# A change to a kernel

A Trainium2 kernel in Tile. Each change is traced through the code before it is run; then its result is given, and at the end why.

## The inputs

From the reference program:

~~~python
D_MODEL = 1024
BATCH = 1
SEQ = 1024
DEPTH = 2
N_META = 16
Q_BLOCK = 128
ROPE_THETA = 10000.0
EPS = 1e-6
MLA_NOPE_DIM = 128
MLA_ROPE_DIM = 64
MLA_V_DIM = 128
MLA_QK_DIM = MLA_NOPE_DIM + MLA_ROPE_DIM
MLA_HEADS = (D_MODEL // 2) // MLA_V_DIM
MLA_Q_RANK = D_MODEL // 4
MLA_KV_RANK = D_MODEL // 8
DIFF_HEAD_DIM = 64
DIFF_V_DIM = 2 * DIFF_HEAD_DIM
DIFF_HEADS = (D_MODEL // 2) // DIFF_V_DIM
MLA_OUT = MLA_HEADS * MLA_V_DIM
DIFF_OUT = DIFF_HEADS * DIFF_V_DIM
MIX_WIDTH = MLA_OUT + DIFF_OUT
IN_SIZES = (MLA_Q_RANK, MLA_KV_RANK, MLA_ROPE_DIM,
            DIFF_HEADS * 2 * DIFF_HEAD_DIM, DIFF_HEADS * 2 * DIFF_HEAD_DIM, DIFF_OUT)
IN_WIDTH = sum(IN_SIZES)
D_FF = -(-8 * D_MODEL // (3 * 256)) * 256
kernel_name = 'hymba_mla_diffattn_swiglu'
_drawn_inputs = setup_inputs
def setup_inputs(seed: int = 0) -> dict:
    key = jax.random.key(seed)
    ks = jax.random.split(key, 24)
    f32 = jnp.float32
    def w(k, shape, fan_in):
        return jax.random.normal(k, shape, f32) * (fan_in ** -0.5)
    def gain(k, shape):
        return 1.0 + 0.02 * jax.random.normal(k, shape, f32)
    return {
        'x': jax.random.normal(ks[0], (BATCH, SEQ, D_MODEL), f32),
        'meta_tokens': jax.random.normal(ks[1], (N_META, D_MODEL), f32),
        'attn_norm': gain(ks[2], (DEPTH, D_MODEL)),
        'w_in': w(ks[3], (DEPTH, D_MODEL, IN_WIDTH), D_MODEL),
        'mla_q_a_norm': gain(ks[4], (DEPTH, MLA_Q_RANK)),
        'w_q_up': w(ks[5], (DEPTH, MLA_Q_RANK, MLA_HEADS * MLA_QK_DIM), MLA_Q_RANK),
        'mla_kv_a_norm': gain(ks[6], (DEPTH, MLA_KV_RANK)),
        'w_kv_up': w(ks[7], (DEPTH, MLA_KV_RANK, MLA_HEADS * (MLA_NOPE_DIM + MLA_V_DIM)), MLA_KV_RANK),
        'mla_q_norm': gain(ks[8], (DEPTH, MLA_QK_DIM)),
        'mla_k_norm': gain(ks[9], (DEPTH, MLA_QK_DIM)),
        'diff_q_norm': gain(ks[10], (DEPTH, DIFF_HEAD_DIM)),
        'diff_k_norm': gain(ks[11], (DEPTH, DIFF_HEAD_DIM)),
        'lambda_q1': 0.1 * jax.random.normal(ks[12], (DEPTH, DIFF_HEAD_DIM), f32),
        'lambda_k1': 0.1 * jax.random.normal(ks[13], (DEPTH, DIFF_HEAD_DIM), f32),
        'lambda_q2': 0.1 * jax.random.normal(ks[14], (DEPTH, DIFF_HEAD_DIM), f32),
        'lambda_k2': 0.1 * jax.random.normal(ks[15], (DEPTH, DIFF_HEAD_DIM), f32),
        'diff_subln': gain(ks[16], (DEPTH, DIFF_V_DIM)),
        'w_o': w(ks[17], (DEPTH, MIX_WIDTH, D_MODEL), MIX_WIDTH),
        'ffn_norm': gain(ks[18], (DEPTH, D_MODEL)),
        'w_gate_up': w(ks[19], (DEPTH, D_MODEL, 2 * D_FF), D_MODEL),
        'w_down': w(ks[20], (DEPTH, D_FF, D_MODEL), D_FF),
    }
def setup_inputs(seed=0):
    import zlib
    import numpy as np
    out = dict(_drawn_inputs(seed))
    spreads = {}
    factors = {'mla_q_a_norm': 8.0,
     'mla_kv_a_norm': 8.0,
     'mla_q_norm': 8.0,
     'mla_k_norm': 8.0,
     'diff_q_norm': 3.907,
     'diff_k_norm': 4.256,
     'diff_subln': 3.709,
     'ffn_norm': 3.155}
    for name, (base, spread) in spreads.items():
        noise = np.random.default_rng([zlib.crc32(name.encode()), seed]).standard_normal(out[name].shape)
        drawn = base * np.exp(spread * noise) if base else spread * noise
        out[name] = __import__('jax').numpy.asarray(drawn.astype(out[name].dtype))
    for name, factor in factors.items():
        out[name] = (out[name] * factor).astype(out[name].dtype)
    return out
~~~

## The kernel

This version passes the check below. Parts that the changes do not touch are left out, as marked.

~~~python
import math
from contextlib import ExitStack
import concourse.bass as bass
import concourse.tile as tile
from concourse import mybir
from concourse._compat import with_exitstack
F32 = mybir.dt.float32
F32R = mybir.dt.float32r
BF16 = mybir.dt.bfloat16
I32 = mybir.dt.int32
AF = mybir.ActivationFunctionType
ALU = mybir.AluOpType
AX = mybir.AxisListType
PSUM = bass.MemoryType.PSUM
P = 128
D = 1024
NC = D // P
DEPTH = 2
SEQ = 1024
NMETA = 16
T = SEQ + NMETA
# ... lines 22 to 24 left out
HD = 64
NOPE = 128
QRANK = 256
KVRANK = 128
# ... lines 29 to 39 left out
WB = 7
CHAIN = -1000
RAWB = 3
# ... lines 43 to 55 left out
DRB = 4
# ... lines 57 to 64 left out
LATE = 3000
# ... lines 66 to 156 left out
class PoolW:
    def __init__(self, rec, cm, name, bufs):
        self.rec, self.cm, self.name, self.bufs = rec, cm, name, bufs
# ... lines 160 to 164 left out
    def tile(self, shape, dtype, tag=None, name=None, bufs=None):
        return self.rec.tile(self.pool, self.name, self.bufs, shape, dtype, tag=tag, name=name, bufs=bufs)
class Recorder:
# ... lines 168 to 173 left out
        self.ops, self.tiles, self.bias = [], {}, 0
# ... lines 175 to 178 left out
    def engine(self, eng):
        rec = self
# ... lines 181 to 184 left out
    def tile(self, pool, pname, pbufs, shape, dtype, tag=None, name=None, bufs=None):
        kw = {"name": name}
        if tag is not None:
            kw["tag"] = tag
        if bufs is not None:
            kw["bufs"] = bufs
        t = pool.tile(shape, dtype, **kw)
        key = (pname, tag or name)
        self.tiles[t.tensor.name] = {"key": key, "bufs": bufs or pbufs, "acc": [], "seq": None, "psum": bass.MemoryType.PSUM in str(t.space).upper()}
        return t
# ... lines 195 to 239 left out
    def cost(eng, name, outs, ins, kw):
# ... lines 241 to 245 left out
        if eng == "tensor":
# ... lines 247 to 251 left out
            if d.endswith("float32"):
                return max(130, 1.75 * n) + (190 if ins[0].shape[0] < 32 < n else 0), 200
            return 60, 200
        if eng == "scalar":
# ... lines 256 to 258 left out
            c += 93 * sum(1 for k in ("bias", "scale") if hasattr(kw.get(k), "ap"))
# ... lines 260 to 262 left out
        if eng == "vector":
# ... lines 264 to 268 left out
            ptr = sum(1 for a in ins[1:] if name.startswith(("tensor_scalar", "scalar_tensor")) and a.shape[-1] == 1)
            return 62 + (0.52 if fast else 1.04) * n + 68 * min(ptr, 1), 150
        if eng == "gpsimd":
# ... lines 272 to 275 left out
            if name == "tensor_scalar":
                return 150 + 0.84 * n + (93 if ins[1:] and ins[1].shape[-1] == 1 else 0), 150
# ... lines 278 to 280 left out
    def transfer(args, kw):
        o = kw["out"] if "out" in kw else args[0]
        b = 1
        for s in o.shape:
            b *= s
        return b * 4 / (360.0 if o.shape[-1] >= 128 else 180.0 if o.shape[-1] >= 64 else 90.0 if o.shape[-1] >= 32 else 9.0)
    def plan(self, bias):
# ... lines 288 to 290 left out
        for nm, t in self.tiles.items():
            if t.get("all"):
                if t["seq"] is None:
                    by_tag.setdefault(t["key"], []).append(nm)
                else:
                    held[t["key"]] = held.get(t["key"], 0) + 1
        seq = {nm: k for q in by_tag.values() for k, nm in enumerate(q)}
# ... lines 298 to 301 left out
        prio = [o.prio + bias.get(o.cls, 0) for o in ops]
# ... lines 303 to 306 left out
        free, port = dict(self.free), dict(self.port)
        dma_free, load = self.dma_free, self.load
        order, got = [], set()
        def try_alloc(i):
            for nm in ops[i].allocs:
# ... lines 312 to 319 left out
                ready[i] = max(ready[i], st["free"].pop(0))
# ... lines 321 to 333 left out
        for i, o in enumerate(ops):
# ... lines 335 to 337 left out
        while done < len(ops):
# ... lines 339 to 371 left out
            order.append((t, o, end, lat0))
# ... lines 373 to 381 left out
            for nm, n in o.names:
                u = users.get(nm)
                if u:
                    u[1] = max(u[1], end + lat0)
                    u[0] -= n
                    if u[0] == 0:
                        k = self.tiles[nm]["key"]
                        if k in state:
                            state[k]["free"].append(u[1])
                            kick(k)
        return max(free.values()), order, (free, port, dma_free, load)
    def flush(self):
        for o in self.ops:
            for p in o.preds.values():
                p.succ.append(o)
            two = {"tensor", "scalar"} <= {p.eng for p in o.preds.values()}
            o.pre = {"vector": 100 if two else 25, "scalar": 40, "gpsimd": 15, "tensor": 40 if o.name == "transpose" else 0}.get(o.eng, 0)
# ... lines 399 to 418 left out
def trunk_kernel(ctx: ExitStack, tc: tile.TileContext, x, meta_tokens, attn_norm, w_in, qa_norm, w_q_up,
                 kva_norm, w_kv_up, mq_norm, mk_norm, dq_norm, dk_norm, lq1, lk1, lq2, lk2, subln, w_o,
                 ffn_norm, w_gu, w_down, rope, out):
    nc = tc.nc
    rec = Recorder(nc, lambda a: isinstance(a, bass.AP))
    A, V, G, PE = rec.engine("scalar"), rec.engine("vector"), rec.engine("gpsimd"), rec.engine("tensor")
    dma = rec.engine("sync").dma_start
    def pool(name, bufs=1, space=None, side=None):
# ... lines 427 to 431 left out
        return PoolW(rec, tc.tile_pool(name=name, bufs=bufs, **kw), name, bufs)
# ... lines 433 to 436 left out
    G.affine_select(out=maskf, in_=maskf, pattern=[[-1, P]], compare_op=ALU.not_equal, fill=1.0,
                    base=0, channel_multiplier=1)
    identr = const.tile([P, P], F32R, name="ident")
    G.tensor_copy(identr, maskf)
    ident = r32(identr)
# ... lines 442 to 444 left out
    G.affine_select(out=maskf, in_=maskf, pattern=[[-1, P]], compare_op=ALU.is_ge, fill=NEG,
                    base=0, channel_multiplier=1)
    maskb = const.tile([P, P], BF16, name="maskb")
    G.tensor_copy(maskb, maskf)
    ones = const.tile([P, 2], F32, name="ones")
    G.memset(ones, 1.0)
    def col(name, src, n):
        t = const.tile([P, n], F32, name=name)
        dma(out=t, in_=src.rearrange("(c p) -> p c", p=P))
        return t
    def acopy(o, i, scale=None):
        if scale is None:
            A.activation(o, i, AF.Copy)
        else:
            A.activation(o, i, AF.Copy, scale=scale)
    def split(hi, lo, src, scale=None, eng=A):
        if eng is G:
            G.tensor_scalar(hi, src, scale, 1.0, ALU.mult, ALU.mult)
        else:
            acopy(hi, src, scale)
        if scale is None:
            V.tensor_sub(lo, src, r32(hi))
        else:
            V.scalar_tensor_tensor(lo, src, scale, r32(hi), ALU.mult, ALU.subtract)
    def rsqrt(pl, y, m, n, eng=None, tag="rs"):
        eng = eng or V
        t = pl.tile([P, n], F32, tag=tag + "t", name=tag + "t")[:m.shape[0]]
# ... lines 472 to 482 left out
    def rsqrt_exp(pl, y, m, n, eng, tag="rs"):
        t = pl.tile([P, n], F32, tag=tag + "t", name=tag + "t")[:m.shape[0]]
        A.activation(t, m, AF.Ln)
        A.activation(y, t, AF.Exp, scale=-0.5)
        eng.tensor_mul(t, y, y)
        eng.tensor_mul(t, t, m)
        eng.tensor_scalar(t, t, -0.5, 1.5, ALU.mult, ALU.add)
        eng.tensor_mul(y, y, t)
    def mm3(*sums):
        n = len(sums[0][1])
        for k in range(n):
            for ps, terms in sums:
                ah, al, bh, bl = terms[k]
                PE.matmul(ps, lhsT=ah, rhs=bh, start=k == 0, stop=False)
                PE.matmul(ps, lhsT=ah, rhs=bl, start=False, stop=False)
                PE.matmul(ps, lhsT=al, rhs=bh, start=False, stop=k == n - 1)
    def mm_meta(ps, mt, w, cols):
        wh, wl = w
        for c in range(NC):
            for k in ((0, 1) if c < NC - 1 else (1, 0)):
                if k == 0:
                    PE.matmul(ps[0:48, cols], lhsT=mt[:, c], rhs=wh[c][:, cols], start=c == 0, stop=c == NC - 1)
                else:
                    PE.matmul(ps[0:NMETA, cols], lhsT=mt[:, c, 0:NMETA], rhs=wl[c][:, cols], start=False, stop=False)
    def meta_sum(o, ps, cols):
        if cols.start:
            G.memset(o[:NMETA, 0:cols.start], 0.0)
# ... lines 510 to 534 stand in the diff
    fc2 = lp.tile([P, NT, 3], F32, name="fc2")
    lps = []
    for l in range(DEPTH):
        lam_init = 0.8 - 0.6 * math.exp(-0.3 * l)
        V.tensor_scalar_mul(gs["g_sub"][:, l], gs["g_sub"][:, l], 1.0 - lam_init)
        rh = lp.tile([P, NT], F32, name=f"rh{l}")
        rh2 = lp.tile([P, NT], F32, name=f"rh2{l}")
        ssh = lp.tile([P, NT], F32, name=f"ssh{l}")
        ssc = lp.tile([P, NT, 3], F32, name=f"ssc{l}")
        for t in (rh, rh2, ssh, ssc):
            G.memset(t, 1.0)
# ... lines 546 to 552 stand in the diff
            V.tensor_scalar_add(nlam_all[:, l:l + 1], nlam_all[:, l:l + 1], -(0.8 - 0.6 * math.exp(-0.3 * l)))
    spill = ctx.enter_context(pool("spill", space=bass.MemoryType.DRAM))
    hsctx = ctx.enter_context(ExitStack())
    hsp = hsctx.enter_context(pool("hs0", side="left"))
    xh = hsp.tile([P, NC, T], F32R, name="hh")
    xl = hsp.tile([P, NC, T], F32R, name="hl")
    hh, hT = [xh[:, c] for c in range(NC)], [xl[:, c] for c in range(NC)]
    def first_weights(l, hd, c):
        return w_in[l, c * P:(c + 1) * P, QRANK + KVRANK + HD:QRANK + KVRANK + HD + 1536].rearrange(
            "p (i n) -> p i n", i=3)[:, :, hd * P:(hd + 1) * P]
    odp = ctx.enter_context(pool("od", bufs=4, side="right"))
    w_next, norm_next = {}, []
    def input_norm(pl, pc, tl, acc, nx):
        for t in tl:
            t0, m = tok(t)
            PE.matmul(pc[:m, t:t + 1], lhsT=acc[:, t0:t0 + m], rhs=ones[:, 0:1], start=True, stop=True)
        a_, b_ = tl[0], tl[-1] + 1
        ss, r_ = nx["ssh"], nx["rh"][:, a_:b_]
        if a_ == 0:
            V.tensor_scalar(ss[:NMETA, 0:1], pc[:NMETA, 0:1], 1.0 / D, EPS, ALU.mult, ALU.add)
        f_ = max(a_, 1)
        V.tensor_scalar(ss[:, f_:b_], pc[:, f_:b_], 1.0 / D, EPS, ALU.mult, ALU.add)
        rsqrt(pl, r_, ss[:, a_:b_], b_ - a_, tag="rn")
        V.tensor_mul(nx["rh2"][:, a_:b_], r_, r_)
    for l in range(DEPTH):
        last = l == DEPTH - 1
        g_attn, g_ffn, g_qa, g_kva, g_qk, g_sub, nlam, rh, rh2, ssh, ssc = (lps[l][k] for k in (
            "g_attn", "g_ffn", "g_qa", "g_kva", "g_qk", "g_sub", "nlam", "rh", "rh2", "ssh", "ssc"))
# ... lines 581 to 584 left out
        def rope_tables(pl, srcs, load=dma, gbias=0):
            cg = pl.tile([P, NT, 2, HD], F32, name="cg")
            sg = pl.tile([P, NT, 2, HD], F32, name="sg")
# ... lines 588 to 590 left out
            for i, src in enumerate(srcs):
                gb = pl.tile([P, 1, HD], F32, name=f"gb{i}")
                rec.bias += gbias
                dma(out=gb[:, 0, :], in_=src.partition_broadcast(P))
                rec.bias -= gbias
                V.tensor_mul(cg[:, :, i, :], cg[:, :, 1, :], gb[:, 0:1, :].to_broadcast([P, NT, HD]))
                V.tensor_mul(sg[:, :, i, :], sg[:, :, 1, :], gb[:, 0:1, :].to_broadcast([P, NT, HD]))
            return cg, sg
        def psum(cx, nm, s, x_, t, v, k_=0):
            return [cx.enter_context(pool(f"{nm}{k}{l}", bufs=n, space=PSUM)) for k, n in
                    (("psS", s), ("psX", x_), ("psT", t), ("psV", v)) + ((("psK", k_),) if k_ else ())]
        wk = {}
# ... lines 603 to 610 left out
        def scores(pi, nm, score_mms, sc, nmaps):
            c0, cn, tiles = PAIRS[pi]
            pp = wk["p"]
            probs = []
            rzs = wk["small"].tile([P, 3, 2], F32, tag="rz", name="rz", bufs=4)
            if nmaps == 2 and tiles[0] == 0:
                G.memset(rzs[:, 0], 1.0)
            for t in tiles:
                if t == 0 and last:
                    continue
                t0, rows = tok(t)
                nk = t0 + rows
# ... lines 623 to 631 left out
                zz = wk["small"].tile([P, 2, 3], F32, tag="zz", name="zz", bufs=4)
                for m in range(nmaps):
                    pm = pp.tile([P, T], F32, tag="pm", name=f"pm{nm}")
                    nb = wk["small"].tile([P, 4], F32, tag="nb", name="nb", bufs=4)
                    ex = []
                    for ti, (k0, n) in enumerate(cuts):
                        s = psS.tile([P, 512], F32, tag="s", name=f"s{nm}")
                        nn = 192 if 16 < n < 192 else n
                        mms = score_mms(m, qo, rows, k0, nn)
                        diag = k0 + n == nk
                        for i, (a_, b_) in enumerate(mms):
                            if nn == 16:
                                a_, b_ = r32(a_), r32(b_)
                            PE.matmul(s[:rows, 0:nn], lhsT=a_, rhs=b_, start=i == 0, stop=(not diag) and i == len(mms) - 1)
                        if diag:
                            PE.matmul(s[:rows, n - rows:n], lhsT=identb[:rows, :rows], rhs=maskb[:rows, :rows],
                                      start=False, stop=True)
                        V.tensor_reduce(nb[:rows, ti:ti + 1], s[:rows, 0:n], AX.X, ALU.max, negate=True)
                        ex.append((ti, k0, n, s))
                    nc_ = len(cuts)
                    if nc_ > 2:
                        V.tensor_reduce(nb[:rows, 0:1], nb[:rows, 0:nc_ - 1], AX.X, ALU.min)
                    if nc_ > 1:
                        V.scalar_tensor_tensor(nb[:rows, 3:4], nb[:rows, 0:1], nb[:rows, nc_ - 1:nc_], sc(m, t)[:rows], ALU.min, ALU.mult)
                    else:
                        V.tensor_mul(nb[:rows, 3:4], nb[:rows, 0:1], sc(m, t)[:rows])
                    for (ti, k0, n, s) in ex:
                        A.activation(pm[:rows, k0:k0 + n], s[:rows, 0:n], AF.Exp, bias=nb[:rows, 3:4],
                                     scale=sc(m, t)[:rows], accum_out=zz[:rows, m, ti:ti + 1])
                    probs.append((t, rows, qo, nk, m, pm))
                if len(cuts) > 1:
                    zs = wk["small"].tile([P, 2], F32, tag="zs", name="zs", bufs=4)
                    V.tensor_reduce(zs[:rows, 0:nmaps], zz[:rows, 0:nmaps, 0:len(cuts)], AX.X, ALU.add)
                    zs = zs[:rows, 0:nmaps]
                else:
                    zs = zz[:rows, 0:nmaps, 0]
                rz = rzs[:rows, t - tiles[0], 0:nmaps]
                V.reciprocal(rz, zs)
                if nmaps == 1:
                    pm = probs[-1][5]
                    G.tensor_scalar(pm[:rows, 0:nk], pm[:rows, 0:nk], rz, 1.0, ALU.mult, ALU.mult)
                else:
                    p0, p1 = probs[-2][5], probs[-1][5]
                    cf = wk["small"].tile([P, 1], F32, tag="cf", name="cf", bufs=2)
                    V.scalar_tensor_tensor(cf[:rows], zs[:, 0:1], nlam[:rows], rz[:, 1:2], ALU.mult, ALU.mult)
                    V.scalar_tensor_tensor(p0[:rows, 0:nk], p1[:rows, 0:nk], cf[:rows, 0:1], p0[:rows, 0:nk], ALU.mult, ALU.add)
                    probs.pop()
            return (probs, rzs) if nmaps == 2 else probs
        def values(pi, nm, probs, vt, token_major):
            c0 = PAIRS[pi][0]
            po = psV.tile([P, 512], F32, tag="v", name=f"po{nm}")
            for i, (t, rows, qo, nk, m, pm) in enumerate(probs):
                blocks = [(0, NMETA, 0)] + [(NMETA + P * b, P, b + 1) for b in range(t)]
                for g in range(0, t + 1, 4):
                    grp = blocks[g:g + 4]
                    pst = psT.tile([P, 512], F32, tag="t", name=f"pt{nm}")
                    ph = wk["pt"].tile([P, 512], F32, tag="ph", name=f"ph{nm}")
                    w = min(nk, P)
                    for gi, (k0, kn, vi) in enumerate(grp):
                        PE.transpose(pst[:w, gi * rows:gi * rows + rows], pm[:rows, k0:k0 + w], ident[:rows, :rows])
                    acopy(ph[:w, 0:len(grp) * rows], pst[:w, 0:len(grp) * rows])
                    for gi, (k0, kn, vi) in enumerate(grp):
                        p_ = ph[:w, gi * rows:gi * rows + rows]
                        if token_major:
                            PE.matmul(po[:rows, i * P:i * P + P], lhsT=p_, rhs=vt[:w, vi, :], start=vi == 0, stop=vi == t)
                        else:
                            PE.matmul(po[:, qo:qo + rows], lhsT=vt[:w, vi, :], rhs=p_, start=vi == 0, stop=vi == t)
            return po
        def compressed_norms(pl, pi, eng):
# ... lines 701 to 703 left out
            V.tensor_mul(sp, sp, rh2[:, ts_, None].to_broadcast([P, nt, 3]))
            m3 = pl.tile([P, 3, 3], F32, tag="m3", name="m3")[:, 0:nt]
            V.tensor_scalar(m3[:, :, 0:1], sp[:, :, 0:1], 1.0 / QRANK, EPS, ALU.mult, ALU.add)
            V.tensor_scalar(m3[:, :, 1:3], sp[:, :, 1:3], 1.0 / KVRANK, EPS, ALU.mult, ALU.add)
            rsqrt(pl, fp.rearrange("p a b -> p (a b)"), m3.rearrange("p a b -> p (a b)"), nt * 3, eng, tag="rc")
            eng.tensor_mul(fp, fp, rh[:, ts_, None].to_broadcast([P, nt, 3]))
            eng.tensor_mul(fc2[:, ts_], fp, fp)
        def early(k, wt, xt, raw_tile):
            for cs in (slice(0, 512), slice(512, D)):
                raw = raw_tile()
                dma(out=raw, in_=w_o[l, (HEADS + k) * P:(HEADS + k + 1) * P, cs])
                split(wt[0][:, cs], wt[1][:, cs], raw)
            split(xt[0][:, base:], xt[1][:, base:], oTd[k][:, base:])
        def early_out(wt, xt, pp, tag, cols, add):
            for c in cols:
                cs = slice(c * P, (c + 1) * P)
                for s0, n in DCH:
                    ps = pp.tile([P, 512], F32, tag=tag, name="pe")[:, 0:n]
                    mm3((ps, [(wt[0][:, cs], wt[1][:, cs], xt[0][:, s0:s0 + n], xt[1][:, s0:s0 + n])]))
                    add(c, h[:, c, s0:s0 + n], ps)
        rec.nc.scalar.preload_act_table_set("natural_log_exp_and_others")
        with ExitStack() as dctx:
            psS, psX, psT, psV, *psK = psum(dctx, "d", *DPS)
            wk["p"] = dctx.enter_context(pool(f"dp{l}", bufs=6, side="right"))
            wk["pt"] = dctx.enter_context(pool(f"dpt{l}", bufs=2, side="right"))
            wk["small"] = dctx.enter_context(pool(f"dsm{l}", bufs=3, side="right"))
# ... lines 730 to 732 left out
            xp = dctx.enter_context(pool(f"dx{l}", bufs=2, side="right"))
            wp = dctx.enter_context(pool(f"dw{l}", side="right"))
            sm = wk["small"]
            scr = hpool.tile([P, NC * T], F32R, tag="h", name="scr")
# ... lines 737 to 743 left out
            AW = QRANK + KVRANK + HD
            mt = tp.tile([P, NC, 48], F32R, name="mt")
            def meta_parts():
                for c in range(NC):
                    A.activation(mt[:, c, 0:NMETA], r32(hh[c])[:, 0:NMETA], AF.Copy)
                    V.tensor_copy(mt[:, c, NMETA:].rearrange("p (k n) -> p k n", k=2),
                                  r32(hT[c])[:, None, 0:NMETA].to_broadcast([P, 2, NMETA]))
            cdr = spill.tile([P, 2, 3, T], F32, name=f"c{l}")
            hds = spill.tile([P, NC, T], F32, name=f"hs{l}")
            def residual(c):
                for a_, b_ in ((0, 400), (400, 784), (784, T)):
                    a_ = max(a_, base)
                    hs = wp.tile([P, AW], F32, tag="raw", name="hsum", bufs=DRB)[:, 0:b_ - a_]
                    G.tensor_add(hs, r32(hh[c])[:, a_:b_], r32(hT[c])[:, a_:b_])
                    dma(out=hds[:, c, a_:b_], in_=hs)
            def x_load(t):
                t0, n = tok(t)
                sx = sm.tile([P, 3], F32, tag="sx", name="sx")
                xt = wk["p"].tile([P, T], F32, tag="pm", name="xt")
                dma(out=xt[:n, 0:D], in_=meta_tokens if t == 0 else x[0, t0 - NMETA:t0 - NMETA + n, :])
                if t in SQP:
                    q0, q1 = [wk["pt"].tile([P, 512], F32, tag="ph", name="sqx") for _ in range(2)]
# ... lines 766 to 770 left out
                for i, (a_, b_) in enumerate(() if t in SQP else ((0, 3), (3, 6), (6, 8))):
                    w = (b_ - a_) * P
                    junk = xp.tile([P, AW], F32, tag="xs", name="junk", bufs=3)
                    A.activation(junk[:n, 0:w], xt[:n, a_ * P:b_ * P], AF.Square, accum_out=sx[:n, i:i + 1])
                for a_, b_ in ((0, 4), (4, 8)):
                    pt = psS.tile([P, 512], F32, tag="s", name="px0").rearrange("p (k n) -> p k n", n=P)
                    for k in range(4):
                        PE.transpose(pt[:, k, :n], xt[:n, (a_ + k) * P:(a_ + k + 1) * P], ident[:n, :n])
# ... lines 779 to 781 left out
            def a_proj(pi):
                if pi == 0:
                    wcur["w"] = wh, wl = [], []
                    rec.bias = WBIAS
                    for c in range(NC):
                        raw = wp.tile([P, AW], F32, tag="raw", name="rawa", bufs=DRB)
                        dma(out=raw, in_=w_in[l, c * P:(c + 1) * P, 0:AW])
                        a_ = scr[:, c * AW:(c + 1) * AW]
                        b_ = scr[:, (8 + c) * AW:(9 + c) * AW]
                        split(a_, b_, raw, g_attn[:, c:c + 1])
                        wh.append(a_)
                        wl.append(b_)
                    rec.bias = 0
# ... lines 795 to 798 left out
                for t in tiles:
                    t0, n = tok(t)
                    px = psX.tile([P, 512], F32, tag="x", name="pa")
                    cx = xp.tile([P, AW], F32, tag="xs", name="cx", bufs=3)
                    if t == 0:
                        cols = slice(QRANK if last else 0, AW)
                        mm_meta(px, mt, (wh, wl), cols)
                        meta_sum(cx, px, cols)
                    else:
                        mm3((px[:n, 0:AW], [(hh[c][:, t0:t0 + n], hT[c][:, t0:t0 + n], wh[c], wl[c]) for c in range(NC)]))
                        acopy(cx[:n], px[:n, 0:AW])
                    G.tensor_copy(kr[:n, t, :], cx[:n, QRANK + KVRANK:AW])
                    sq = xp.tile([P, 256], F32, tag="sq", name="sqc")
                    for i, (a_, b_) in enumerate(((0, QRANK), (QRANK, QRANK + KVRANK), (QRANK + KVRANK, AW))):
                        A.activation(sq[:n, 0:b_ - a_], cx[:n, a_:b_], AF.Square, accum_out=ssc[:n, t, i:i + 1])
                    pt = psX.tile([P, 512], F32, tag="x", name="pct")
                    p3 = pt[:, 0:384].rearrange("p (c n) -> p c n", c=3)
                    for c in range(3):
                        PE.transpose(p3[:, c, :n], cx[:n, c * P:(c + 1) * P], ident[:n, :n])
                    cu = xp.tile([P, AW], F32R, tag="xs", name="cu", bufs=3)[:, 0:384].rearrange("p (c n) -> p c n", c=3)
                    split(cu[:, :, :n], cv[:, :, t0 - c0:t0 - c0 + n], p3[:, :, :n])
                    A.dma_start(out=cdr[:, 0, :, t0:t0 + n], in_=r32(cu[:, :, :n]))
                (G.dma_start, dma, A.dma_start)[CVQ[pi]](out=cdr[:, 1, :, c0:c0 + cn], in_=r32(cv[:, :, 0:cn]))
                if pi < FCP:
                    compressed_norms(sm, pi, G)
            def d_weights(hd):
                wcur["w"] = wh, wl = [], []
                rec.bias = WBIAS
                for c in range(NC):
                    if l > 0 and hd == 0 and c in w_next:
# ... lines 829 to 835 stand in the diff
                    a_ = scr[:, c * 384:(c + 1) * 384]
                    b_ = scr[:, (8 + c) * 384:(9 + c) * 384]
                    split(a_, b_, raw, g_attn[:, c:c + 1], G if l == 0 and hd == 0 and c in WPOOL else A)
                    wh.append(a_)
                    wl.append(b_)
                rec.bias = 0
            def d_proj(unit, _):
                hd, pi = unit
                if hd == HEADS:
                    return a_proj(pi)
                if pi == 0:
                    if hd > 0:
                        d_weights(hd)
                    for c in HC[hd]:
                        residual(c)
                    wcur["v"] = kp.tile([P, NT, P], F32, tag="vt", name="vt", bufs=2)
                    G.memset(wcur["v"][:, 0, :], 0.0)
                (wh, wl), vt, kt = wcur["w"], wcur["v"], kts[hd % 2]
                c0, cn, tiles = PAIRS[pi]
                nt = len(tiles)
                ss = sm.tile([P, 3, 4], F32, tag=f"ss{nt}", name="ss")
                rs = sm.tile([P, 3, 4], F32, tag="rs", name="rs")
                ys = []
                if nt == 3:
                    G.memset(ss, 1.0)
                pxs = {}
                for grp in ((tiles,) if pi == 3 else [(t,) for t in (tiles[-2:] + tiles[:-2] if pi == 0 and hd in TORD[l] else tiles)]):
                    sums = []
                    for t in grp:
                        t0, n = tok(t)
                        first = l > 0 and hd == 0 and pi == 1
# ... lines 867 to 870 left out
                        sums.append((pxs[t][:n, 0:384], [(hh[c][:, t0:t0 + n], hT[c][:, t0:t0 + n], wh[c], wl[c])
                                                         for c in range(NC)]))
                    if sums:
                        mm3(*sums)
                for ti, t in enumerate(tiles):
                    t0, n = tok(t)
                    px = pxs[t]
                    xs = xp.tile([P, AW], F32, tag="xs", name="xs", bufs=3)
                    if t == 0:
                        meta_sum(xs, px, slice(P if last else 0, 384))
                    else:
                        acopy(xs[:n, 0:256], px[:n, 0:256])
                    acopy(vt[:n, t, :], (xs if t == 0 else px)[:n, 256:384], rh[:n, t:t + 1])
                    sq = xp.tile([P, 256], F32, tag="sq", name="sq")
                    A.activation(sq[:n, 0:256], xs[:n, 0:256], AF.Square)
                    V.tensor_reduce(ss[:n, ti, :], sq[:n, 0:256].rearrange("p (m d) -> p m d", d=HD), AX.X, ALU.add)
                    y = xp.tile([P, 2, 2, HD], F32, tag="y", name="y", bufs=3)
                    w = xp.tile([P, 2, 2, HD], F32, tag="w", name="w")
                    x4 = xs[:n, 0:256].rearrange("p (i m d) -> p i m d", i=2, m=2)
                    V.tensor_mul(y[:n], x4, cg[:n, t, :, None, :].to_broadcast([n, 2, 2, HD]))
                    V.tensor_mul(w[:n], x4, sg[:n, t, :, None, :].to_broadcast([n, 2, 2, HD]))
                    G.tensor_add(y[:n, :, :, 0:32], y[:n, :, :, 0:32], w[:n, :, :, 32:64])
                    G.tensor_add(y[:n, :, :, 32:64], y[:n, :, :, 32:64], w[:n, :, :, 0:32])
                    ys.append(y)
                r2b = rh2[:, tiles[0]:tiles[0] + nt, None].to_broadcast([P, nt, 4])
                r1b = rh[:, tiles[0]:tiles[0] + nt, None].to_broadcast([P, nt, 4])
                V.scalar_tensor_tensor(ss[:, 0:nt], ss[:, 0:nt], 1.0 / HD, r2b, ALU.mult, ALU.mult)
# ... lines 898 to 903 left out
                for ti, t in enumerate(tiles):
                    t0, n = tok(t)
                    PE.transpose(pq[:, t0 - c0:t0 - c0 + n], ys[ti][:n, 0].rearrange("p m d -> p (m d)"), ident[:n, :n])
# ... lines 907 to 917 left out
                for ti, t in enumerate(tiles):
                    t0, n = tok(t)
                    V.tensor_mul(ys[ti][:n, 1], ys[ti][:n, 1], rs[:n, ti, 2:4, None].to_broadcast([n, 2, HD]))
                    PE.transpose(pk[:, t0 - c0:t0 - c0 + n], ys[ti][:n, 1].rearrange("p m d -> p (m d)"), ident[:n, :n])
# ... lines 922 to 926 left out
                def score_mms(m, qo, rows, k0, n, qt=qt, ql=ql, kt=kt):
                    return [(q_[:, m, qo:qo + rows], kt[:, m, k0:k0 + n]) for q_ in (qt, ql)]
# ... lines 929 to 937 left out
            def d_values(unit, st):
                hd, pi = unit
                if hd == HEADS:
# ... lines 941 to 943 left out
                f0 = probs[0][0] - tiles[0]
                tiles = [p[0] for p in probs]
                nt = len(tiles)
                po = values(pi, "d", probs, st[1], True).rearrange("p (i n) -> p i n", n=P)
                so = sm.tile([P, 3], F32, tag=f"so{nt}", name="so")
                ro = sm.tile([P, 3], F32, tag="ro", name="ro")
                ot = xp.tile([P, 3, P], F32, tag="ot", name="ot", bufs=1)
                if nt == 3:
                    G.memset(so, 1.0)
                for i, t in enumerate(tiles):
                    n = tok(t)[1]
                    sqo = xp.tile([P, P], F32, tag="sqo", name="sqo", bufs=2)
                    A.activation(sqo[:n], po[:n, i], AF.Square, scale=rz[:n, f0 + i, 0:1], accum_out=so[:n, i:i + 1])
                V.tensor_scalar(so[:, 0:nt], so[:, 0:nt], 1.0 / P, EPS, ALU.mult, ALU.add)
                rsqrt_exp(sm, ro[:, 0:nt], so[:, 0:nt], nt, G, tag="ro")
                G.tensor_mul(ro[:, 0:nt], ro[:, 0:nt], rz[:, f0:f0 + nt, 0])
                if nt == 3:
                    V.tensor_scalar_mul(ot[:NMETA, 0], po[:NMETA, 0], ro[:NMETA, 0:1])
                f_ = nt - 2
                V.tensor_mul(ot[:, f_:nt], po[:, f_:nt], ro[:, f_:nt, None].to_broadcast([P, 2, P]))
                pt = psV.tile([P, 512], F32, tag="v", name="pot")
                q0 = tok(tiles[0])[0]
                for i, t in enumerate(tiles):
                    t0, n = tok(t)
# ... lines 968 to 973 stand in the diff
                        x_load(t)
                    s_ = slice(tl[0], tl[-1] + 1)
                    V.tensor_scalar(ssh[:, s_], ssh[:, s_], 1.0 / D, EPS, ALU.mult, ALU.add)
                    rsqrt(sm, rh[:, s_], ssh[:, s_], len(tl))
                    V.tensor_mul(rh2[:, s_], rh[:, s_], rh[:, s_])
# ... lines 979 to 984 stand in the diff
                d_weights(0)
                norm_next.pop()(sm, psV.tile([P, 512], F32, tag="v", name="pc"))
            rec.bias = TLB if l == 0 else 0
            cg, sg = rope_tables(tp, (dq_norm[l], dk_norm[l]))
            rec.bias = 0
            pipeline([(hd, pi) for hd in range(HEADS + 1) for pi in range(4)], (d_proj, d_scores, d_values), DAH, DOR)
            rec.bias = EBIAS[0]
            h = hpool.tile([P, NC, T], F32, tag="h", name="h")
            eraw = wk["p"].tile([P, T], F32, tag="pm", name="eraw")
            raws = [eraw[:, 0:512], eraw[:, 512:D]]
            ewt, ext = [[wk["p"].tile([P, T], F32R, tag="pm", name=nm) for _ in range(2)] for nm in ("ewt", "ext")]
            early(0, ewt, ext, lambda: raws.pop(0))
            def add(c, o, ps):
                if c in E0V:
                    V.tensor_copy(o, ps)
                else:
                    acopy(o, ps)
            early_out(ewt, ext, psS, "s", range(NC - 1, -1, -1), add)
            rec.bias = 0
            rec.flush()
        hsctx.close()
        with ExitStack() as mctx:
            psS, psX, psT, psV, *psK = psum(mctx, "m", *MPS)
            omp = octx.enter_context(pool(f"om{l}", bufs=4, side="right"))
            oTm = [omp.tile([P, T], F32, tag="o", name=f"oTm{k}") for k in range(HEADS)]
            oT = oTm + oTd
            xp = mctx.enter_context(pool(f"mx{l}", bufs=2, side="right"))
            wp = mctx.enter_context(pool(f"mw{l}", bufs=2, side="right"))
            tp = mctx.enter_context(pool(f"mtab{l}", side="right"))
            wk["small"] = mctx.enter_context(pool(f"msm{l}", bufs=3, side="right"))
            wk["p"] = mctx.enter_context(pool(f"mp{l}", bufs=4, side="right"))
            qp = mctx.enter_context(pool(f"mq{l}", bufs=2, side="right"))
            wk["pt"] = mctx.enter_context(pool(f"mpt{l}", bufs=2, side="right"))
# ... lines 1018 to 1021 left out
            for c0, c1 in ((0, 272), (272, 528), (528, T)):
                dma(out=r32(chl)[:, :, :, c0:c1], in_=cdr[:, :, :, c0:c1])
                if c0 == 0:
                    cg, sg = rope_tables(tp, (mq_norm[l, NOPE:NOPE + HD], mk_norm[l, NOPE:NOPE + HD]), dma, GBB)
            for pi in range(FCP, 4):
                rec.bias = FCB
                compressed_norms(wk["small"], pi, V)
                rec.bias = 0
            sm = wk["small"]
            QW = NOPE + HD
            def m_weights(hd):
                rq = wp.tile([P, 2, QW], F32, tag="rq", name="rq", bufs=1)
                dma(out=rq, in_=w_q_up[l, :, hd * QW:(hd + 1) * QW].rearrange("(c p) n -> p c n", p=P))
                rkv = wp.tile([P, 2 * P], F32, tag="rkv", name="rkv", bufs=1)
                dma(out=rkv, in_=w_kv_up[l, :, hd * 256:(hd + 1) * 256])
                qh = wp.tile([P, 2, QW], F32R, tag="qh", name="qh")
                ql = wp.tile([P, 2, QW], F32R, tag="ql", name="ql")
                for c in range(2):
                    split(qh[:, c], ql[:, c], rq[:, c], g_qa[:, c:c + 1])
                kvh = wp.tile([P, 256], F32R, tag="kvh", name="kvh")
                kvl = wp.tile([P, 256], F32R, tag="kvl", name="kvl")
                split(kvh, kvl, rkv, g_kva[:, 0:1])
                wcur["w"] = qh, ql, kvh, kvl
            def m_proj(unit, _):
                hd, pi = unit
                if hd in RH:
                    k = 4 * RH.index(hd) + pi
                    for c in range(k * NC // (4 * len(RH)), (k + 1) * NC // (4 * len(RH))):
                        residual_add(c)
                if pi == 0:
                    if hd > 0:
                        m_weights(hd)
# ... lines 1054 to 1065 left out
                for ti, t in enumerate(tiles):
# ... lines 1067 to 1072 left out
                    xs = xp.tile([P, 512], F32, tag="xs", name="mxs", bufs=6)
                    if t == 0 and last:
                        G.memset(xs[:n, 0:QW], 0.0)
                    else:
                        acopy(xs[:n, 0:QW], px[:n, 0:QW])
                    acopy(xs[:n, 256:512], px[:n, 256:512])
                    V.tensor_scalar_mul(vt[:n, t, :], xs[:n, 384:512], fkv)
                    sq = xp.tile([P, QW], F32, tag="sq", name="msq")
                    A.activation(sq[:n], xs[:n, 0:QW], AF.Square, accum_out=ss[:n, ti, 0:1])
                    A.activation(sq[:n, 0:NOPE], xs[:n, 256:384], AF.Square, accum_out=ss[:n, ti, 1:2])
                    y = xp.tile([P, 256], F32, tag="y", name="my", bufs=4)
                    w = xp.tile([P, HD], F32, tag="w", name="mw")
                    xr = xs[:n, NOPE:QW]
# ... lines 1086 to 1089 left out
                    ys.append((y, xs))
                if hd == 0:
                    rec.bias = KRB
                    k_rope(pi)
                    rec.bias = 0
# ... lines 1095 to 1107 left out
                for ti, t in enumerate(tiles):
                    t0, n = tok(t)
                    PE.transpose(pq[:, t0 - c0:t0 - c0 + n], ys[ti][1][:n, 0:128], ident[:n, :n])
                split(qt[:, 0, 0:cn], qt[:, 1, 0:cn], pq[:, 0:cn], g_qk[:, 0:1])
                pk = (psK[0] if psK else psT).tile([P, 512], F32, tag="k" if psK else "t", name="mpk")
                for ti, t in enumerate(tiles):
# ... lines 1114 to 1116 left out
                    PE.transpose(pk[:, t0 - c0:t0 - c0 + n], ys[ti][0][:n, 128:256], ident[:n, :n])
                split(kt[:, 0, c0:c0 + cn], kt[:, 1, c0:c0 + cn], pk[:, 0:cn])
                pr_ = (psK[0] if psK else psT).tile([P, 512], F32, tag="k" if psK else "t", name="mpr")
                for ti, t in enumerate(tiles):
                    t0, n = tok(t)
                    PE.transpose(pr_[:, t0 - c0:t0 - c0 + n], ys[ti][0][:n, 0:128], ident[:n, :n])
# ... lines 1123 to 1129 left out
                def score_mms(m, qo, rows, k0, n, qt=qt, kt=kt):
                    q_ = [qt[:, i, qo:qo + rows] for i in range(4)]
# ... lines 1132 to 1137 left out
            def early_add(m):
                def add(c, o, ps):
                    if c % 4 < m:
                        et = cp_.tile([P, 512], F32, tag="et", name="et", bufs=ETB)[:, 0:ps.shape[-1]]
# ... lines 1142 to 1148 left out
            early(1, *e1, lambda: cp_.tile([P, 512], F32, tag="et", name="raw", bufs=ETB))
            def residual_add(c):
                for s0, n in DCH:
                    et = cp_.tile([P, 512], F32, tag="et", name="hr", bufs=ETB)[:, 0:n]
                    dma(out=et, in_=hds[:, c, s0:s0 + n])
                    G.tensor_add(h[:, c, s0:s0 + n], h[:, c, s0:s0 + n], et)
            def k_rope(pi):
                tl = PAIRS[pi][2]
                ts_, nt = slice(tl[0], tl[-1] + 1), len(tl)
                w = xp.tile([P, 2, 3, HD], F32, tag="wr", name="wr", bufs=1)[:, :, 0:nt]
# ... lines 1159 to 1163 left out
            def m_scores(unit, st):
                if unit == (0, 0):
                    rec.bias = EBIAS[1]
                    early_out(*e1, psS, "s", range(NC), early_add(2))
                    rec.bias = 0
# ... lines 1169 to 1174 left out
            pipeline([(hd, pi) for hd in range(HEADS) for pi in range(4)], (m_proj, m_scores, m_values), MAH, MOR)
            ews = cp_.tile([P, 6, T], F32R, tag="ch", name="ews")
            ewt, ext = [ews[:, 0], ews[:, 1]], [ews[:, 2], ews[:, 3]]
            rec.bias = EBIAS[2]
            early(2, ewt, ext, lambda: cp_.tile([P, 512], F32, tag="et", name="raw", bufs=ETB))
            rec.bias = EBIAS[3]
            early_out(ewt, ext, psX, "x", range(NC), early_add(1))
            rec.bias = 0
            rec.flush()
# ... lines 1184 to 1191 left out
        hsp = hsctx.enter_context(pool(f"hs{l + 1}", bufs=NC, side="left"))
        adr = spill.tile([P, NJ // 2 - 2, 7, HN], F32, name=f"a{l}")
        adp = spill.tile([P, 4, T], F32, name=f"ap{l}")
        hdr = spill.tile([P, NC, T], F32, name=f"h{l}")
        with ExitStack() as fctx:
            wp = fctx.enter_context(pool(f"fw{l}", bufs=WB, side="right"))
# ... lines 1198 to 1205 left out
            def halves(nm):
                t = {k: hsp.tile([P, T], F32R, tag=nm, name=f"{nm}{k}") for k in sorted(range(NC), key=lambda k: k - 4 in EARLY)}
                return [t[k] for k in range(NC)]
            def raw_tile(src, nm, nb=4):
                raw = wp.tile([P, T], F32, tag="raw", name=nm, bufs=RAWB)[:, 0:256 * nb].rearrange("p (c n) -> p c n", c=nb)
                dma(out=raw, in_=src.rearrange("(c p) n -> p c n", p=P))
                return raw
            def operand(src):
                nb = src.shape[1]
                hi = wp.tile([P, 4, P], F32R, tag="wh", name="wh")[:, 0:nb]
                lo = wp.tile([P, 4, P], F32R, tag="wl", name="wl")[:, 0:nb]
                split(hi, lo, src)
                return hi, lo
            def product(ps, n, w, b, s0, first, stop=True, more=False):
                kw = dict(skip_group_check=True) if more else {}
                wh, wl = w
                for c in range(len(b)):
                    bh, bl = (x[:, s0:s0 + n] for x in b[c])
                    PE.matmul(ps, lhsT=wh[:, c], rhs=bh, start=first and c == 0, stop=False, **kw)
                    PE.matmul(ps, lhsT=wh[:, c], rhs=bl, start=False, stop=False, **kw)
                    PE.matmul(ps, lhsT=wl[:, c], rhs=bh, start=False, stop=stop and c == len(b) - 1, **kw)
# ... lines 1227 to 1230 left out
            def squares(acc, src, n, first):
                if first:
                    A.activation(acc, src, AF.Square)
                else:
                    sq = tp.tile([P, UW], F32, tag="s1", name="sqf")
                    A.activation(sq[:, 0:n], src, AF.Square)
# ... lines 1237 to 1239 left out
            hn = [None] * NC
            B11, B12, B21, B22 = [], [], [], []
            T1, T2, T3, T4 = [], [], [], []
            def norm_chunk(ck):
                acc, (s0, n) = accs[ck], CHK[ck]
                rec.bias = CHAIN
                pc = nbank("pc")
                cs = slice(ck * NS, ck * NS + NS)
                for i, (a_, m) in enumerate(SEG):
                    PE.matmul(pc[:m, i:i + 1], lhsT=acc[:, a_:a_ + m], rhs=ones[:, 0:1], start=True, stop=True)
# ... lines 1250 to 1271 left out
            def combos(ck):
# ... lines 1273 to 1280 left out
                xs = [(r32(hn[c]), r32(hn[c + 4])) for c in range(4)]
# ... lines 1282 to 1455 left out
            places = [(omp, "o")] * 2 + [(hsp, "nh"), (hsp, "nl")] * NC + [(odp, "o")] * 4 + [(omp, "o")] * 2
            count = [0]
            def place(nm):
                pl, tag = places[count[0] % len(places)]
                count[0] += 1
                return pl.tile([P, T], F32R, tag=tag, name=nm)
# ... lines 1462 to 1477 left out
                        rb = wp.tile([P, T], F32, tag="raw", name="rb", bufs=RAWB)[:, 0:1024].rearrange("p (j n) -> p j n", j=2)
                        dma(out=rb, in_=w_down[l, r0 + 4 * P:r0 + 6 * P, 256 * p:256 * p + 512].rearrange("(j p) n -> p j n", p=P))
                    rd = wp.tile([P, T], F32, tag="raw", name="rd2", bufs=RAWB)[:, 0:1024].rearrange("p (q j n) -> p q j n", q=2, j=2)
# ... lines 1481 to 1559 left out
            for j0 in (0, NJ - 2):
# ... lines 1561 to 1567 left out
                    ra = wp.tile([P, T], F32, tag="raw", name="ra", bufs=RAWB)
# ... lines 1569 to 1575 left out
                        rd = wp.tile([P, T], F32, tag="raw", name="rd", bufs=RAWB)[:, 0:D].rearrange("p (j n) -> p j n", j=2)
# ... lines 1577 to 1585 left out
                if final and not last:
                    for c in range(WN):
                        w2 = odp.tile([P, T], F32R, tag="o", name="wnext")
                        raw = wp.tile([P, T], F32, tag="raw", name="rawn", bufs=RAWB)[:, 0:384]
# ... lines 1590 to 1645 left out
def kernel(**inputs):
# ... lines 1647 to 1654 left out
    for name, arr in feeds:
        a = _np.ascontiguousarray(arr)
        arrays[f"in_{name}_dram"] = a
        args.append(nc.dram_tensor(f"in_{name}_dram", a.shape, _mybir.dt.from_np(a.dtype), kind="ExternalInput").ap())
    for i, (shape, dtype) in enumerate(_OUTS):
        dt = _mybir.dt.from_np(_np.dtype(dtype))
        args.append(nc.dram_tensor(f"out_{i}_dram", shape, dt, kind="ExternalOutput").ap())
# ... lines 1662 to 1667 left out
~~~

## The check

Each version is built for the chip and then run in the instruction-level simulator with its race detector on. The run must end, and the outputs must be finite and agree with the reference within bounds. A version can fail by a data race, a semaphore race, a deadlock, NaN or inf, wrong values, a read of memory that it has not written, or a refusal by the build. The simulator fills memory that was never written with NaN and refuses most reads of bytes that still belong to an earlier tile. Tile gives a tile its slot at its first write; tiles of one tag take their slots in the order in which the code first writes them, while other ready work may be reordered; a deadlock over slots is found when the kernel is built. The race detector takes semaphore waits and drains, with what follows from them, as order. Queue order serves between TensorE's matmuls and transposes, except in the row-tile case below; on another engine it does not order a compute instruction's write after an earlier compute instruction's read, whatever the distance. It also counts as data races, when nothing orders them, two engines on one PSUM bank and 32-partition quadrant, reads included; two matmuls from different row tiles of one tiling mode into one bank and quadrant; and two Pool instructions in which different Q7 cores both read or both write the same 16 partitions, the cores being counted from each operand's start partition. A wait on an engine's compute instruction covers its earlier compute instructions. Most reads of SBUF or PSUM bytes last written under another tensor's name are refused, padding included.

## Change 1, to the kernel above

~~~diff
--- before.py
+++ after.py
@@ -510,25 +510,41 @@
         acopy(o[:NMETA, cols], ps[0:NMETA, cols])
         V.tensor_add(o[:NMETA, cols], o[:NMETA, cols], ps[32:32 + NMETA, cols])
     lp = ctx.enter_context(pool("layers", side="left"))
-    def gain(name, src, n, late=True):
-        t = lp.tile([P, DEPTH, n], F32, name=name)
-        rec.bias = LATE if late else 0
-        dma(out=t, in_=src.rearrange("l (c p) -> p l c", p=P))
+    GAINS = (("g_ffn", ffn_norm), ("g_qa", qa_norm), ("g_kva", kva_norm), ("g_sub", subln), ("g_k", mk_norm[:, 0:NOPE]),
+             ("g_qk", mq_norm[:, 0:NOPE]))
+    gs, places, row = {"g_attn": lp.tile([P, DEPTH, NC], F32, name="g_attn")}, [], 0
+    gall = lp.tile([P, DEPTH * (NC + 6) + 4 * DEPTH], F32, name="gains")
+    for name, src in GAINS:
+        n = DEPTH * src.shape[1] // P
+        gs[name] = gall[:, row:row + n].rearrange("p (l n) -> p l n", l=DEPTH)
+        places.append((row, n, src.rearrange("l (c p) -> (l c) p", p=P)))
+        row += n
+    lamv = gall[:HD, row:row + 4 * DEPTH].rearrange("p (k l) -> p l k", k=4)
+    g_k = gs.pop("g_k")
+    lams = lp.tile([P, DEPTH, 2], F32, name="lams")
+    lam4 = lp.tile([HD, DEPTH, 2], F32, name="lam4")
+    nlam_all = lp.tile([P, DEPTH], F32, name="nlam")
+    def first_gains(pl, pp):
+        rows = pl.tile([P, 448], F32, tag="xs", name="grow", bufs=3)[:DEPTH * NC, 0:P]
+        dma(out=rows, in_=attn_norm.rearrange("l (c p) -> (l c) p", p=P))
+        pg = pp.tile([P, 512], F32, tag="v", name="pga")[:, 0:DEPTH * NC]
+        PE.transpose(pg, rows, ident[:DEPTH * NC, :DEPTH * NC])
+        V.tensor_copy(gs["g_attn"].rearrange("p l c -> p (l c)"), pg)
+    def other_gains(pl, pp):
+        rec.bias = LATE
+        n_ = row + 4 * DEPTH
+        rows = pl.tile([P, 448], F32, tag="xs", name="grow2", bufs=3)[:n_, 0:P]
+        G.memset(rows, 0.0)
+        for r, n, src in places:
+            A.dma_start(out=rows[r:r + n], in_=src)
+        for k, src in enumerate((lq1, lk1, lq2, lk2)):
+            A.dma_start(out=rows[row + k * DEPTH:row + (k + 1) * DEPTH, 0:HD], in_=src)
+        pg = pp.tile([P, 512], F32, tag="v", name="pgo")[:, 0:n_]
+        PE.transpose(pg, rows, ident[:n_, :n_])
+        V.tensor_copy(gall, pg)
+        V.tensor_mul(gs["g_qk"], gs["g_qk"], g_k)
+        V.tensor_mul(lam4, lamv[:, :, 0::2], lamv[:, :, 1::2])
         rec.bias = 0
-        return t
-    gs = dict(g_attn=gain("g_attn", attn_norm, NC, False), g_ffn=gain("g_ffn", ffn_norm, NC), g_qa=gain("g_qa", qa_norm, 2),
-              g_kva=gain("g_kva", kva_norm, 1), g_sub=gain("g_sub", subln, 1))
-    g_k = gain("g_k", mk_norm[:, 0:NOPE], 1)
-    gs["g_qk"] = gain("g_qk", mq_norm[:, 0:NOPE], 1)
-    V.tensor_mul(gs["g_qk"], gs["g_qk"], g_k)
-    lams = lp.tile([P, DEPTH, 2], F32, name="lams")
-    lam4 = lp.tile([HD, DEPTH, 4], F32, name="lam4")
-    nlam_all = lp.tile([P, DEPTH], F32, name="nlam")
-    rec.bias = LATE
-    for k, src in enumerate((lq1, lk1, lq2, lk2)):
-        dma(out=lam4[:, :, k], in_=src.rearrange("l d -> d l"))
-    rec.bias = 0
-    V.tensor_mul(lam4[:, :, 0:2], lam4[:, :, 0::2], lam4[:, :, 1::2])
     kr = lp.tile([P, NT, HD], F32, name="kr")
     G.memset(kr, 0.0)
     fc = lp.tile([P, NT, 3], F32, name="fc")
@@ -546,7 +562,7 @@
         lps.append(dict({k: v[:, l] for k, v in gs.items()}, nlam=nlam_all[:, l:l + 1], rh=rh, rh2=rh2, ssh=ssh, ssc=ssc))
     def lambdas(pp):
         pl = pp.tile([P, 512], F32, tag="v", name="pl")
-        PE.matmul(pl[:, 0:2 * DEPTH], lhsT=ones[:HD, 0:1].to_broadcast([HD, P]), rhs=lam4[:, :, 0:2], start=True, stop=True)
+        PE.matmul(pl[:, 0:2 * DEPTH], lhsT=ones[:HD, 0:1].to_broadcast([HD, P]), rhs=lam4, start=True, stop=True)
         A.activation(lams.rearrange("p a b -> p (a b)"), pl[:, 0:2 * DEPTH], AF.Exp)
         V.tensor_sub(nlam_all, lams[:, :, 1], lams[:, :, 0])
         for l in range(DEPTH):
@@ -829,7 +845,12 @@
                         wh.append(w_next[c][0])
                         wl.append(w_next[c][1])
                         continue
-                    raw = wp.tile([P, AW], F32, tag="raw", name="raw", bufs=DRB)[:, 0:384]
+                    if l == 0 and hd == 0 and c >= DRB:
+                        if c % 2 == 0:
+                            two = wk["p"].tile([P, T], F32, tag="pm", name="raw2")
+                        raw = two[:, 384 * (c % 2):384 * (c % 2) + 384]
+                    else:
+                        raw = wp.tile([P, AW], F32, tag="raw", name="raw", bufs=DRB)[:, 0:384]
                     rec.bias = RLB[c] if l == 0 and hd == 0 else WBIAS
                     dma(out=raw.rearrange("p (i n) -> p i n", i=3), in_=first_weights(l, hd, c))
                     rec.bias = WBIAS
@@ -968,6 +989,7 @@
                     PE.transpose(pt[:, t0 - q0:t0 - q0 + n], ot[:n, i], ident[:n, :n])
                 acopy(oTd[hd][:, q0:c0 + cn], pt[:, 0:c0 + cn - q0], g_sub)
             if l == 0:
+                first_gains(xp, psV)
                 for pi in range(4):
                     tl = PAIRS[pi][2]
                     for t in tl:
@@ -979,6 +1001,7 @@
                     if pi == 0:
                         meta_parts()
                         d_weights(0)
+                other_gains(xp, psV)
                 lambdas(psV)
             else:
                 meta_parts()
~~~

### Trace

1. The hunks, in order.
- Hunk 1: the per-name `gain` DMAs and the `lam4` DMAs go. In come `gall` (`[P, 36]`, pool `lp`), an unwritten `g_attn` tile, the views `gs[name]`, `g_k` and `lamv`, a `[HD, 2, 2]` `lam4`, and the helpers `first_gains` and `other_gains`. The helpers use SBUF tag `xs` of `xp` and PSUM tag `v` of `psV`. A top-level name `places` is added.
- Hunk 2: the `rhs` of the `lambdas` matmul becomes the whole `lam4`.
- Hunk 3: for `l == 0, hd == 0, c >= DRB`, `raw` is half of a `pm` tile named `raw2`.
- Hunk 4: `first_gains(xp, psV)` is called before the `x_load` loop of layer 0.
- Hunk 5: `other_gains(xp, psV)` is called before `lambdas(psV)`.

2. Column layout of `gall`, with `n = DEPTH * src.shape[1] // P`:
- `g_ffn`: 2·1024/128 = 16, columns 0..15.
- `g_qa`: 2·256/128 = 4, columns 16..19.
- `g_kva`: 2, columns 20..21.
- `g_sub`: 2, columns 22..23.
- `g_k`: 2, columns 24..25.
- `g_qk`: 2, columns 26..27.

So `row` = 28, and `lamv` covers columns 28..35. The width is `DEPTH * (NC + 6) + 4 * DEPTH` = 28 + 8 = 36, and `n_` = 36. The counts agree.

3. Does `"l (c p) -> (l c) p"` merge for the sliced norms? `mk_norm[:, 0:NOPE]` has row stride 192 and width 128, so c has size 1 and `(l c)` is l alone, stride 192, count 2. For the unsliced sources the l stride equals c·128, for example 256 = 2·128 for `qa_norm`. One step describes each merged dim. The builder's handling of the size-1 case is not printed.

4. Who writes `g_sub` before its first read? In the old code, `gain("g_sub", subln, 1)` issued `dma(out=t, ...)` at the top level. That DMA stood ahead of the unchanged loop:

`for l in range(DEPTH): ... V.tensor_scalar_mul(gs["g_sub"][:, l], gs["g_sub"][:, l], 1.0 - lam_init)`

The DMA was the writer that this VectorE read depended on, and it is removed. Now `gs["g_sub"]` is `gall[:, 22:24]` viewed as `[P, 2, 1]`. Trip l = 0 reads and writes `gall[:, 22]` with factor 1 − 0.2 = 0.8. Trip l = 1 does the same on `gall[:, 23]` with factor 1 − (0.8 − 0.6·e^−0.3) ≈ 0.644.

5. Does anything write `gall` earlier in program order? Between `gall = lp.tile(...)` and that loop stand the view definitions, the `lams`, `lam4`, `nlam_all` and `kr` tiles, two `def`s, `G.memset(kr, 0.0)`, the `fc`/`fc2` tiles and `lps = []`. None touches `gall`. The only full writer is `V.tensor_copy(gall, pg)` inside `other_gains`, which is called within `with ExitStack() as dctx:` of layer 0, after the `x_load` loop. In program order it follows the multiplies. The diff leaves the multiply line in place and adds no copy of it to `other_gains`, although the `g_qk` and `lam4` products were moved there.

6. Can reordering rescue it? Dependencies follow the access history in program order. The multiply comes first, so `V.tensor_copy(gall, pg)` is recorded as a write after the multiply's read and write of columns 22 and 23, and is held behind it. The `Recorder` may also reorder at `rec.flush()`, and its dependency tracking is left out. The multiply has no `LATE` bias, whereas `other_gains` sets `rec.bias = LATE`. The first access to `gall` is therefore the multiply's read of `gall[:, 22]` on 128 partitions, bytes no instruction has written under the name `gains`. This is a read of unwritten memory on every schedule that respects program-order dependencies.

7. What follows if the run goes past that read? The multiply stores NaN·0.8 into column 22. `V.tensor_copy(gall, pg)` then overwrites all 36 columns with raw values. `acopy(oTd[hd][...], pt[...], g_sub)` in `d_values` scales by the raw `subln` gain, without 1 − `lam_init`. The differential heads come out 1/0.8 = 1.25 times too large in layer 0 and about 1.55 times in layer 1. The NaN does not survive to an output, but the values are wrong.

8. `first_gains`. `rows` is `[16, 128]` of an `xs` tile shaped `[P, 448]`. This matches `AW` = 256 + 128 + 64 = 448 with `bufs=3`, so the tag does not grow. The DMA fills all 16×128. The transpose gives `pg` `[128, 16]` with `ident[:16, :16]`, and the copy fills `g_attn` with column l·8 + c. Its first reader is `split(..., g_attn[:, c:c + 1], ...)` in `d_weights(0)`, which comes later in program order than hunk 4's call. The `v` slot is released after the copy.

9. `other_gains`. `G.memset(rows, 0.0)` covers `[36, 128]`, which includes columns 64..127 of rows 28..35 that the lambda DMAs skip. The ten ScalarE-queue DMAs write disjoint partition ranges after the memset, and the transpose reads after all of them under Tile's tracking. Row 28 + 2k + l holds lambda vector k of layer l, which matches `"p (k l) -> p l k"`. `lamv[:, :, 0::2]` selects q1, q2 and `1::2` selects k1, k2, so `lam4[:, l]` is (q1·k1, q2·k2) as before. Both SBUF inputs start at partition 0. The Trainium skill, "VectorE: DVE Perf Modes", names inputs in different quadrants as the hang condition, so that condition is not met.

10. Hunk 2. `lam4` is now contiguous with 4 columns, written in full by `V.tensor_mul(lam4, ...)` before `lambdas(psV)`. The output `pl[:, 0:4]` matches. On tag `v`, `pga`, `pgo` and `pl` are each read out by an instruction that needs no later `v` tile, so even one slot suffices.

11. Hunk 3, run by hand with `DRB` = 4.
- c = 0..3 use tag `raw`.
- c = 4 allocates `two` and takes columns 0:384; c = 5 takes 384:768.
- c = 6 allocates a second tile; c = 7 takes its 384:768.

768 ≤ T = 1040, and `two` is defined at c = 4 before its use. Each half is filled by its DMA before `split` reads it. The `pm` tag has 6 slots. The earlier `xt` tiles free through squares and transposes that do not depend on `d_weights`, and the `raw2` tiles free through splits that need only `g_attn`. No slot cycle forms.

12. The name `places`. The FFN section rebinds `places` in the same function scope. `other_gains` runs only at `l == 0`, before that assignment, so it sees the gain list. `row` is still 28 at the call, as far as the printed lines show.

13. Weighing. Hunks 2 to 5 trace clean: shapes agree, writers precede readers, and slots free. The fault is in hunk 1, where the `g_sub` scaling was left ahead of the new writer of `gall`. Its read of unwritten `gall[:, 22]` occurs at the start of the kernel. The wrong values of step 7 could show only at the final comparison, and the NaN is overwritten before use. The forecast is a failure by a read of memory never written, with wrong values as the fallback.

Verdict before the run: it reads memory that it has not written, or goes out of bounds (chance of passing: 2 in 100).

### Result

The version read memory that it had not written, or went out of bounds.

~~~text
RuntimeError: Attempt to read data for sbuf tensor gains_72 (id: 12) accessed memory that's uninitialized
~~~

## Trying a fix

Steps 4 to 6 found this fault. The message's `gains_72` is the tile named `gains`, that is `gall`, whose column 22 the `g_sub` multiply reads unwritten. A repair can run that scaling after `V.tensor_copy(gall, pg)` in `other_gains`, beside the moved `g_qk` product.

~~~diff
--- before.py
+++ after.py
@@ -544,4 +544,6 @@
         V.tensor_copy(gall, pg)
         V.tensor_mul(gs["g_qk"], gs["g_qk"], g_k)
+        for l in range(DEPTH):
+            V.tensor_scalar_mul(gs["g_sub"][:, l], gs["g_sub"][:, l], 1.0 - (0.8 - 0.6 * math.exp(-0.3 * l)))
         V.tensor_mul(lam4, lamv[:, :, 0::2], lamv[:, :, 1::2])
         rec.bias = 0
@@ -553,5 +555,4 @@
     for l in range(DEPTH):
         lam_init = 0.8 - 0.6 * math.exp(-0.3 * l)
-        V.tensor_scalar_mul(gs["g_sub"][:, l], gs["g_sub"][:, l], 1.0 - lam_init)
         rh = lp.tile([P, NT], F32, name=f"rh{l}")
         rh2 = lp.tile([P, NT], F32, name=f"rh2{l}")
~~~

Both columns of `g_sub` are now written by the copy, scaled once, and only then read by `acopy` in `d_values`, so the unwritten read and the unscaled gain both go. No tile or slot is added. The remaining risk is a fault that the early stop hid, such as the slots of `xs`, `v` or `pm`, whose allocation lines are partly left out. The built version reached the simulator, which speaks against a slot deadlock. Chance of passing: 90 in 100.

The patched version passed the check.

The run confirms that the read of unwritten `gall` is gone and the outputs agree with the reference; the patched version was not run on a chip. The patch cures the fault: each column of `g_sub` is scaled once, after its load and before `d_values`. It gives up no part of the change and adds only the order that the data needs. The assignment `lam_init` stays in the loop with no printed reader. The removal and the insertion were run only together.

## Why change 1 failed

The rule comes from the check: most reads of memory that no earlier instruction has written are refused, this VectorE read among them, and Tile takes "earlier" from program order. Before the change, `dma(out=t, ...)` in `gain("g_sub", subln, 1)` wrote the tile ahead of the multiply.

The code settles that a chip is harmed too (not run): the copy overwrites the scaled columns, so `g_sub` lacks its factor.

The trace in hindsight. The forecast was right, and steps 4 to 6 decided it. Step 6 rested on the `Recorder`'s left-out dependency tracking; the message settles that no reordering put the copy first. Steps 3 and 12 rested on unprinted builder handling and left-out lines; the patched version keeps the size-1 `rearrange` and the name `places`, and it passed. Step 7's wrong values were not run, since the failing version stopped at the read; the patched version keeps the factor because the multiply follows the copy.

To carry over. When a tile's load is moved from the top level into a helper called later, list every read and every in-place update of that tile, including unchanged lines reached through views, and check that each still follows the new writer in program order.
